# A change to a kernel

A Trainium2 kernel in raw Bass for eight cores. Each change is traced through the code before it is run; then its result is given, and at the end why.

## The inputs

From the reference program:

~~~python
D_MODEL = 1024
BATCH = 8
SEQ = 4096
DEPTH = 2
HEAD_DIM = 64
N_HEADS_A = 6
N_HEADS_C = 6
WIDTH_A = N_HEADS_A * HEAD_DIM
WIDTH_C = N_HEADS_C * HEAD_DIM
WIDTH_B = D_MODEL - WIDTH_A - WIDTH_C
POOL_WINDOWS = (2, 4, 8, 16)
N_POOL_GROUPS = len(POOL_WINDOWS)
POOL_GROUP_DIM = WIDTH_B // N_POOL_GROUPS
DILATED_CONFIGS = ((128, 1), (512, 4), (2048, 16))
GRID_W = 64
NA_ROWS_MAX = 8
NA_COLS = 16
D_FF = -(-(8 * D_MODEL) // (3 * 256)) * 256
PROJ_WIDTH = 3 * WIDTH_A + WIDTH_B + 3 * WIDTH_C
EPS = 1e-6
NEG = -1e30
def setup_inputs(seed: int = 0) -> dict:
    key = jax.random.key(seed)
    ks = jax.random.split(key, 16)
    f32 = jnp.float32
    nrm = lambda k, shape, sc: jax.random.normal(k, shape, f32) * sc
    return {
        "x": nrm(ks[0], (BATCH, SEQ, D_MODEL), 1.0),
        "c": nrm(ks[1], (BATCH, D_MODEL), 1.0),
        "w_ada": nrm(ks[2], (DEPTH, D_MODEL, 6 * D_MODEL), D_MODEL ** -0.5),
        "b_ada": nrm(ks[3], (DEPTH, 6 * D_MODEL), 0.02),
        "norm_mix": 1.0 + nrm(ks[4], (DEPTH, D_MODEL), 0.05),
        "w_in": nrm(ks[5], (DEPTH, D_MODEL, PROJ_WIDTH), D_MODEL ** -0.5),
        "norm_a_out": 1.0 + nrm(ks[6], (DEPTH, WIDTH_A), 0.05),
        "norm_c_out": 1.0 + nrm(ks[7], (DEPTH, WIDTH_C), 0.05),
        "w_pool": nrm(ks[8], (DEPTH, N_POOL_GROUPS, POOL_GROUP_DIM, POOL_GROUP_DIM), POOL_GROUP_DIM ** -0.5),
        "pool_scale": 1.0 + nrm(ks[9], (DEPTH, WIDTH_B), 0.1),
        "rpb": nrm(ks[10], (DEPTH, N_HEADS_C, 2 * NA_ROWS_MAX - 1, 2 * NA_COLS - 1), 0.1),
        "w_out": nrm(ks[11], (DEPTH, D_MODEL, D_MODEL), D_MODEL ** -0.5),
        "norm_ffn": 1.0 + nrm(ks[12], (DEPTH, D_MODEL), 0.05),
        "w_ffn_in": nrm(ks[13], (DEPTH, D_MODEL, 2 * D_FF), D_MODEL ** -0.5),
        "w_ffn_out": nrm(ks[14], (DEPTH, D_FF, D_MODEL), D_FF ** -0.5),
        "norm_final": 1.0 + nrm(ks[15], (D_MODEL,), 0.05),
    }
~~~

## The kernel

This version passes the check below. Parts that the changes do not touch are left out, as marked.

~~~python
import numpy as np
import concourse.bass as bass
import concourse.mybir as mybir
from concourse.bass_utils import run_bass_kernel_spmd
F32 = mybir.dt.float32
BF16 = mybir.dt.bfloat16
AF = mybir.ActivationFunctionType
ALU = mybir.AluOpType
S_ = 4096
D_ = 1024
DFF = 2816
NJ = DFF // 128
PW = 2560
EPS = 1e-6
NEGB = -30000.0
NCOL = 8 + 2 * 8
QK_COLS = (0, 128, 256, 384, 512, 640, 1408, 1536, 1664, 1792, 1920, 2048)
Q_SCALE = (0.125, 0.125, 0.125, 1.0, 1.0, 1.0, 0.125, 0.125, 0.125, 1.0, 1.0, 1.0)
def host_constants():
    j = np.arange(128)[:, None]
    c = np.arange(256)[None, :]
    rel = (c - 64) - j
# ... lines 23 to 48 left out
DIL = (1, 4, 16)
N_SEG = 53
SEG_BASE = (0, 17, 37)
def a_groups():
    return [(bi, d, c, g) for bi, d in enumerate(DIL) for c in range(d) for g in range((S_ // d) // 256)]
def block_span(d, b):
    n = S_ // d
    q0 = max(0, b * 128 - 64)
    q1 = min(n, b * 128 + 192)
    return q0, q1, q0 - (b * 128 - 64)
def seg_span(d, sg):
    if d == 16:
        return 0, 256
    return max(0, 256 * sg - 64), min(S_ // d, 256 * sg + 192)
def seg_index(bi, d, c, sg):
    return SEG_BASE[bi] + c * (1, 5, 1)[bi] + sg
# ... lines 65 to 78 left out
def closed_segments(d, g):
    if d == 16:
        return [0]
    return [g, g + 1] if g == S_ // d // 256 - 1 else [g]
def seg_done_wait(n):
    return (True, n + 1) if n < 17 else (False, n - 16)
# ... lines 85 to 121 left out
def pool_pieces(tt):
    out = []
    for b in range(max(0, 4 * tt - 1), min(32, 4 * tt + 5)):
        qa = max(128 * b - 8, 512 * tt)
        qb = min(128 * b + 136, 512 * tt + 512)
        out.append((b, qa - 512 * tt, qb - 512 * tt, qa - (128 * b - 8)))
    return out
def build_nc():
    nc = bass.Bass("TRN2", target_bir_lowering=False, dynamic_dma_scratch_size=2048)
    dt_in = lambda n, s, d=F32: nc.dram_tensor(n, s, d, kind="ExternalInput").ap()
# ... lines 132 to 146 left out
    y_out = nc.dram_tensor("y", [S_, D_], F32, kind="ExternalOutput").ap()
    dscr = lambda n, s, d: nc.dram_tensor(n, s, d, kind="Internal").ap()
    qk_scr = dscr("qk_scr", [12, 128, S_], BF16)
    v_scr = dscr("v_scr", [2, S_, 576], BF16)
    den_scr = dscr("den_scr", [2, 2, S_], F32)
    rec_scr = dscr("rec_scr", [2, 2, S_], F32)
    xs1 = dscr("xs1", [S_, D_], F32)
    wi_scr = dscr("wi_scr", [2, D_, 2 * DFF], BF16)
    win_scr = dscr("win_scr", [D_, PW], BF16)
    wo_scr = dscr("wo_scr", [2, DFF, D_], BF16)
    ada_scr = dscr("ada_scr", [6, D_], F32)
    mix_scr = dscr("mix_scr", [8, 128, S_], BF16)
    place = [(nc.sbuf_base + 63) // 64 * 64]
    def sb(name, shape, dt):
        n = 2 if dt == BF16 else 4
        for s in shape[1:]:
            n *= s
        t = nc.alloc_sbuf_tensor_at(name, shape, dt, offset=place[0])
        place[0] += (n + 63) // 64 * 64
        return t
    psall = nc.alloc_psum_tensor("psall", [128, 8 * 512], F32)
# ... lines 168 to 190 left out
    wst = sb("wst", [128, D_], F32)
    hf = sb("hf", [128, D_], F32)
    hb = [sb("hb%d" % i, [128, D_], BF16) for i in range(2)]
    band = sb("band_sb", [128, 3, 4, 144], F32)
    wpf = sb("wpf", [128, 2, 128], F32)
    wpb = sb("wpb", [128, 2, 128], BF16)
    xts = [sb("xt%d" % i, [128, 4, D_], F32) for i in range(2)]
    hTs = [sb("hT%d" % i, [128, 8, 512], BF16) for i in range(2)]
    qst = [sb("qst%d" % i, [128, 512], BF16) for i in range(4)]
    vst = [sb("vst%d" % i, [128, 4, 9, 64], BF16) for i in range(2)]
    utok = [sb("utok%d" % i, [128, 4, 256], F32) for i in range(3)]
    pd = [sb("pd%d" % i, [128, 512], BF16) for i in range(2)]
    pst = [sb("pst%d" % i, [128, 512], BF16) for i in range(2)]
    place[0] = stage0
    QT = [sb("QT%d" % i, [128, S_], BF16) for i in range(2)]
    KT = [sb("KT%d" % i, [128, S_], BF16) for i in range(2)]
    Vd = [sb("Vd%d" % i, [128, 32, 192], BF16) for i in range(3)]
    BA = sb("BA", [128, 3, 6, 512], BF16)
    EC = sb("EC", [128, 6, 23 * 64], BF16)
    ET = [sb("ET%d" % i, [128, 2, 512], BF16) for i in range(3)]
    PT = [sb("PT%d" % i, [128, 2, 512], BF16) for i in range(3)]
    mixst = sb("mixst", [128, S_], BF16)
    Rc = sb("Rc", [128, 64], F32)
    acc0 = sb("acc0", [128, 2, S_], F32)
    at_acc1 = place[0]
    acc = [acc0, sb("acc1", [128, 2, S_], F32)]
    place[0] = at_acc1
    rpst = [sb("rpst%d" % i, [128, 23 * 64], F32) for i in range(2)]
    cmk = sb("cmk", [128, 23 * 64], BF16)
    place[0] = stage0
    xt3s = [sb("xt3_%d" % i, [128, 4, D_], F32) for i in range(2)]
    mxs = [sb("mx%d" % i, [128, 8, 512], BF16) for i in range(2)]
    h2f = sb("h2f", [128, D_], F32)
    fot = [sb("fot%d" % i, [128, 512], F32) for i in range(2)]
    adaw3 = [sb("adaw3_%d" % i, [128, 512], F32) for i in range(2)]
    at_nfb = place[0]
    nfb = sb("nfb_sb", [128, D_], F32)
    place[0] = at_nfb
    adac3 = sb("adac3", [128, D_], F32)
    h2 = sb("h2", [128, 4, D_], BF16)
    hT3 = sb("hT3", [128, 8, 512], BF16)
    actb = sb("actb", [128, NJ, 512], BF16)
    wis = [sb("wis%d" % i, [128, 2, 8, 512], BF16) for i in range(2)]
    wosb = sb("wosb", [128, NJ, D_], BF16)
    sil = [sb("sil%d" % i, [128, 512], F32) for i in range(2)]
    osq = [sb("osq%d" % i, [128, 3, 512], BF16) for i in range(2)]
    ssqf = sb("ssqf", [128, 4], F32)
    rsf = sb("rsf", [128, 4], F32)
    rsm = sb("rsm", [128, 8], F32)
    sem = nc.alloc_semaphore
    s_stage = sem("stage_done")
    s_const = sem("const_pool")
# ... lines 243 to 268 left out
    s_qk, s_av = [sem("qk_in%d" % i) for i in range(2)], [sem("v_in%d" % i) for i in range(3)]
    s_sc, s_ex, s_pt, s_pv = sem("score_pe"), sem("exp_act"), sem("p_dve"), sem("pv_pe")
    s_sgA, s_sgD = sem("seg_act"), sem("seg_dve")
    s_cD, s_cO = sem("c_den_act"), sem("c_out_dve")
    s_den, s_rc, s_rec, s_ro, s_rb = sem("den_out"), sem("den_in"), sem("recip_dve"), sem("rec_out"), sem("rec_in")
    s_nrm, s_mxo = sem("norm_dve"), sem("mix_out")
    s_x3 = [[sem("x3_in%d_%d" % (i, s)) for s in range(4)] for i in range(2)]
    s_x3o = [[sem("x3_out%d_%d" % (i, s)) for s in range(4)] for i in range(2)]
# ... lines 277 to 288 left out
    AG, CG = a_groups(), c_groups()
    NA, NC = len(AG), len(CG)
    NG = 3 * NA + 3 * NC
    PAIR_BASE = [p * NA for p in range(3)] + [3 * NA + p * NC for p in range(4)]
    MIX_ROW = (0, 1, 2, 5, 6, 7)
    NP1 = 22 + 7 * 26 + 4
    def pair_of(i):
        p = i // NA if i < 3 * NA else 3 + (i - 3 * NA) // NC
        return p, i - PAIR_BASE[p]
    def tile_base(tt):
        return 0 if tt == 0 else 22 + 26 * (tt - 1)
    def v_base(tt):
        return tile_base(tt) + (14 if tt == 0 else 16)
    PROJ_AT = {4 + 2 * q: q for q in range(8)}
    SQ_AT = {4 * s + 7: s for s in range(4)}
    ADA0 = (G1, SC2, SH2, G2)
    ADA1 = (SC1, SH1, G1, SC2, SH2, G2)
    def quad_done(n):
        t, q = divmod(n, 6)
        return t * 22 + min(22, 4 * (q + 1))
    def proj_bank(tt, q):
        return 0 if tt == 0 and q % 2 == 1 else 4
    def sync_engine():
        e = nc.sync
        n_stage = 0
        def stage_end():
            nonlocal n_stage
            n_stage += 1
            e.drain().then_inc(s_stage, 1)
            e.wait_ge(s_stage, 5 * n_stage)
        e.dma_start(out=cols[:, :], in_=colpack).then_inc(s_cols, 16)
        n_aqk, n_cqk = 0, 0
        for l in range(2):
            x_src = x_in if l == 0 else xs1
            e.dma_start(out=wpf[:, :, :], in_=w_pool[l]).then_inc(s_wp, 16)
            def load_x(tt):
                if tt >= 2:
                    e.wait_ge(s_h, 4 * (l * 8 + tt - 1))
                e.dma_start(out=xts[tt % 2][:, :, :], in_=x_src[tt * 512:(tt + 1) * 512, :].rearrange("(s p) d -> p s d", p=128)).then_inc(s_x[tt % 2], 16)
# ... lines 328 to 340 left out
            else:
                load_x(0)
                e.dma_start(out=A1b[:, :], in_=ada_scr[0:1, :].broadcast_to([128, D_])).then_inc(s_a1in, 16)
                e.dma_start(out=sh1b[:, :], in_=ada_scr[1:2, :].broadcast_to([128, D_])).then_inc(s_a1in, 16)
                e.dma_start(out=nmb[0][:, :], in_=norms[1, 0]).then_inc(s_nm[0], 16)
                e.wait_ge(s_winc, 16 * 8)
# ... lines 347 to 351 left out
            if l == 1:
                for v, dst in ((2, g1b), (3, A2b), (4, sh2b), (5, g2b)):
                    e.dma_start(out=dst[:, :], in_=ada_scr[v:v + 1, :].broadcast_to([128, D_])).then_inc(s_a2in, 16)
            def load_wout(k):
                n = l * 8 + k
                if n > 0:
                    e.wait_ge(s_wout, n)
                e.dma_start(out=wst[:, :], in_=w_out[l, k * 128:(k + 1) * 128, :]).then_inc(s_wst, 16)
            def evicted(g):
                if g % 2 == 0:
                    e.wait_ge(s_evD, g // 2 + 1)
                else:
                    e.wait_ge(s_evA, (g + 1) // 2)
            def store_pool(tt, g):
                for ch in range(2):
                    evicted(l * NP1 + g + ch)
                    e.dma_start(out=mix_scr[3 + ch, :, tt * 512:(tt + 1) * 512], in_=pst[ch][:, :]).then_inc(s_pst[ch], 16)
# ... lines 369 to 387 left out
            for i in range(2):
                e.wait_ge(s_vst[i], 16 * 8 * (l + 1))
                e.wait_ge(s_pst[i], 16 * 8 * (l + 1))
            stage_end()
            def load_qk(p):
                qi, ki = (p, 3 + p) if p < 3 else (3 + p, 6 + p)
                if p >= 2:
                    e.wait_ge(s_sc, l * NG + PAIR_BASE[p - 1])
                e.dma_start(out=QT[p % 2][:, :], in_=qk_scr[qi]).then_inc(s_qk[p % 2], 16)
                e.dma_start(out=KT[p % 2][:, :], in_=qk_scr[ki]).then_inc(s_qk[p % 2], 16)
            def load_v(p, bi):
                d = DIL[bi]
                src = v_scr[0][:, p * 192:(p + 1) * 192].rearrange("(jb q r) f -> q r jb f", r=d, q=128)
                for r in range(d):
                    e.dma_start(out=Vd[bi][:, r * (32 // d):(r + 1) * (32 // d), :], in_=src[:, r, :, :]).then_inc(s_av[bi], 16)
            def load_vc(p):
                e.dma_start(out=Vd[p][:, :, :], in_=v_scr[1][:, p * 192:(p + 1) * 192].rearrange("(t q) f -> q t f", q=128)).then_inc(s_av[p], 16)
            def bounce(p):
                P = l * 6 + p
                sl = p % 2
                if p < 3:
                    e.wait_ge(s_sgA, 17 * (l * 3 + p + 1))
                    e.wait_ge(s_sgD, 36 * (l * 3 + p + 1))
                else:
                    e.wait_ge(s_cD, 8 * (l * 3 + p - 2))
                    e.wait_ge(s_cO, 8 * (l * 3 + p - 2))
                for h in range(2):
                    e.dma_start(out=den_scr[sl, h:h + 1, :].rearrange("h (a b) -> h a b", a=16),
                                in_=acc[sl][64 - 64 * h:65 - 64 * h, h, :].rearrange("p (a b) -> p a b", a=16)).then_inc(s_den, 16)
                e.wait_ge(s_den, 32 * (P + 1))
                e.dma_start(out=Rc[:, :], in_=den_scr[sl].rearrange("h (s w) -> (h s) w", w=64)).then_inc(s_rc, 16)
                e.wait_ge(s_rec, P + 1)
                e.dma_start(out=rec_scr[sl].rearrange("h (s w) -> (h s) w", w=64), in_=Rc[:, :]).then_inc(s_ro, 16)
                e.wait_ge(s_ro, 16 * (P + 1))
                for h in range(2):
                    e.dma_start(out=acc[sl][64 * h:64 * h + 64, 1 - h, :], in_=rec_scr[sl, h:h + 1, :].broadcast_to([64, S_])).then_inc(s_rb, 16)
            def store_mix(p):
                P = l * 6 + p
                for c in range(4):
                    e.wait_ge(s_nrm, 4 * P + c + 1)
                    e.dma_start(out=mix_scr[MIX_ROW[p], :, c * 1024:(c + 1) * 1024], in_=mixst[:, c * 1024:(c + 1) * 1024]).then_inc(s_mxo, 16)
            load_qk(0)
            load_v(0, 0)
            e.wait_ge(s_av[0], 16 * (l * 4 + 1))
            load_v(0, 1)
# ... lines 433 to 438 left out
            for p in range(6):
                if p > 0:
                    bounce(p - 1)
                    if p + 1 < 6:
                        load_qk(p + 1)
                if p < 3:
                    for bi in range(3):
                        e.wait_ge(s_pv, l * NG + PAIR_BASE[p] + 16 * (bi + 1))
                        if p < 2:
                            load_v(p + 1, bi)
                        else:
                            load_vc(bi)
                        if bi == 1 and p > 0:
                            store_mix(p - 1)
                else:
                    store_mix(p - 1)
            bounce(5)
            store_mix(5)
            e.wait_ge(s_mxo, 16 * 24 * (l + 1))
            stage_end()
            def load_quad(n):
                N = l * 48 + n
                if N >= 2:
                    e.wait_ge(s_fi, quad_done(N - 2))
                q = n % 6
                w = 512 if q < 5 else 256
                for gi in range(2):
                    e.dma_start(out=wis[N % 2][:, gi, :, 0:w], in_=wi_scr[l][:, gi * DFF + q * 512:gi * DFF + q * 512 + w].rearrange("(k p) c -> p k c", p=128)).then_inc(s_wi[N % 2], 16)
            def load_mix(tt):
                t = l * 8 + tt
                if t >= 2:
                    e.wait_ge(s_op, 8 * (t - 1))
                    e.wait_ge(s_osq, 2 * (t - 1))
                e.dma_start(out=mxs[t % 2][:, :, :], in_=mix_scr[:, :, tt * 512:(tt + 1) * 512].rearrange("k p n -> p k n")).then_inc(s_mx[t % 2], 16)
            def load_x3(tt):
                t = l * 8 + tt
                for s in range(4):
                    if t >= 2:
                        e.wait_ge(s_x3o[t % 2][s], 16 * (t // 2))
                    e.dma_start(out=xt3s[t % 2][:, s, :], in_=x_src[tt * 512 + s * 128:tt * 512 + (s + 1) * 128, :]).then_inc(s_x3[t % 2][s], 16)
            load_mix(0)
            load_x3(0)
            e.wait_ge(s_wic, 16 * 8 * (l + 1))
            load_quad(0)
            load_quad(1)
            e.wait_ge(s_woc, 16 * 4 * (l + 1))
            for part in range(2):
                e.dma_start(out=wosb[:, part * 11:(part + 1) * 11, :],
                            in_=wo_scr[l, part * 1408:(part + 1) * 1408, :].rearrange("(j p) n -> p j n", p=128)).then_inc(s_wo, 16)
            load_mix(1)
            load_x3(1)
            if l == 1:
                e.dma_start(out=nfb[:, :], in_=nfb_in).then_inc(s_nfb, 16)
            for tt in range(8):
                for q in range(2, 6):
                    load_quad(tt * 6 + q)
                if tt + 2 < 8:
                    load_mix(tt + 2)
                if tt + 1 < 8:
                    load_quad(tt * 6 + 6)
                    load_quad(tt * 6 + 7)
                if tt + 2 < 8:
                    load_x3(tt + 2)
            for i in range(2):
                for s in range(4):
                    e.wait_ge(s_x3o[i][s], 16 * 4 * (l + 1))
            stage_end()
    def tensor_engine():
        e = nc.tensor
        n_stage = 0
        def stage_end():
            nonlocal n_stage
            n_stage += 1
            e.drain().then_inc(s_stage, 1)
            e.wait_ge(s_stage, 5 * n_stage)
        e.wait_ge(s_const, 5)
        pt1 = pb[0].bitcast(BF16)
        for l in range(2):
# ... lines 517 to 521 left out
            def spread(v, hv):
                e.wait_ge(s_ap, 8 * (v + 1))
                if 2 * v + hv > 0:
                    e.wait_ge(s_ad, 2 * v + hv)
                e.matmul(pb[1], lhsT=onesf[:, :], rhs=adac[v % 2][:, hv * 512:(hv + 1) * 512], start=True, stop=True).then_inc(s_am, 1)
            def turn(tt, s):
                n = (l * 8 + tt) * 4 + s
                e.wait_ge(s_h, n + 1)
                if n > 0:
                    e.wait_ge(s_hT, n)
                for c in range(8):
                    mm = e.transpose(out=pt1[:, c * 128:(c + 1) * 128], in_=hb[n % 2][:, c * 128:(c + 1) * 128], identity=identb[:, :])
                mm.then_inc(s_tr, 1)
            def bank_free(g):
                if g >= 6:
                    G = l * NP1 + g - 6
                    if g % 2 == 0:
                        e.wait_ge(s_evD, G // 2 + 1)
                    else:
                        e.wait_ge(s_evA, (G + 1) // 2)
            def pooled(tt, g):
                G = l * NP1 + tile_base(min(tt + 1, 7))
# ... lines 544 to 557 left out
            def pool_linear(g):
                for ch in range(2):
                    bank_free(g + ch)
                    G = l * NP1 + g - 2 + ch if g == tile_base(8) + 2 else l * NP1 + g - 10 + ch
                    if ch == 0:
                        e.wait_ge(s_wpb, l + 1)
                        e.wait_ge(s_evD, G // 2 + 1)
                    else:
                        e.wait_ge(s_evA, (G + 1) // 2)
                    e.matmul(pb[2 + (g + ch) % 6], lhsT=wpb[:, ch, :], rhs=pd[ch][:, :], start=True, stop=True).then_inc(s_p1, 1)
# ... lines 568 to 613 left out
            def scores(i):
                p, gi = pair_of(i)
                T = l * NG + i
# ... lines 617 to 621 left out
                Q, K = QT[p % 2], KT[p % 2]
# ... lines 623 to 640 left out
            def values(i):
                p, gi = pair_of(i)
                T = l * NG + i
                e.wait_ge(s_pt, T + 1)
                if p < 3:
# ... lines 646 to 648 left out
                    for bb in range(2):
                        b = 2 * g + bb
                        for sg, qa, qb, opens, closes in block_pieces(d, b):
                            n = seg_index(bi, d, c, sg)
                            N = p * N_SEG + n
# ... lines 654 to 663 left out
                else:
# ... lines 665 to 673 left out
                    if opens and n >= 2:
                        e.wait_ge(s_cD, l * 24 + n - 1)
                        e.wait_ge(s_cO, l * 24 + n - 1)
                    bo, bd = pb[4 + 2 * (n % 2)], pb[5 + 2 * (n % 2)]
                    for bx, (m, off, runs) in enumerate(blocks):
# ... lines 679 to 681 left out
                        for hh, bank in enumerate((bo, bd)):
                            mm = e.matmul(bank[:, o:o + nr * 64], lhsT=Vd[pc][:, m, hh * 64:hh * 64 + 128],
                                          rhs=PT[i % 3][:, hh, off:off + nr * 64], start=first, stop=last, skip_group_check=True)
                mm.then_inc(s_pv, 1)
            scores(0)
            scores(1)
# ... lines 688 to 694 left out
            def row_sums(tt, mi):
                t = l * 8 + tt
                e.wait_ge(s_osq, 2 * t + mi + 1)
                if mi == 0 and tt > 0:
                    e.wait_ge(s_xo, 24 * t)
                if mi == 0 and l == 0 and tt >= 3:
                    e.wait_ge(s_ad3, 2 * min(6, tt - 2))
                for s in range(4):
                    for c in range(3):
                        mm = e.matmul(pb[6][:, (mi * 4 + s) * 2:(mi * 4 + s) * 2 + 2], lhsT=osq[mi][:, c, s * 128:(s + 1) * 128],
                                      rhs=onesb[:, 0:2], start=(c == 0), stop=(c == 2), skip_group_check=True)
                mm.then_inc(s_oss, 1)
            def proj(tt, q):
                t = l * 8 + tt
                s, nh = divmod(q, 2)
                G = t * 8 + q
                b = proj_bank(tt, q)
                if q == 0:
                    e.wait_ge(s_wout, 8 * (l + 1))
                    e.wait_ge(s_mx[t % 2], 16 * (t // 2 + 1))
                    if tt > 0:
                        e.wait_ge(s_fad, 8 * (t - 1))
                if tt > 0 and q > 0:
                    e.wait_ge(s_xo, 3 * G)
                if tt == 0 and q >= 2:
                    e.wait_ge(s_xo, 3 * (G - 1))
                for pq, ks in ((0, (0, 1, 2)), (1, (3, 4)), (2, (5, 6, 7))):
                    if q == 0 and pq == 2:
                        e.wait_ge(s_rm1, t + 1)
                    for k in ks:
                        mm = e.matmul(pb[b + pq], lhsT=mxs[t % 2][:, k, s * 128:(s + 1) * 128],
                                      rhs=wout_sb[:, k, nh * 512:(nh + 1) * 512], start=(k == ks[0]), stop=(k == ks[-1]))
                mm.then_inc(s_op, 1)
            def turn(tt, s):
                t = l * 8 + tt
                e.wait_ge(s_h2, 4 * t + s + 1)
                if 4 * t + s > 0:
                    e.wait_ge(s_hT3, 4 * t + s)
                for c in range(8):
                    mm = e.transpose(out=ptr[:, c * 128:(c + 1) * 128], in_=h2[:, s, c * 128:(c + 1) * 128], identity=identb[:, :])
                mm.then_inc(s_tr3, 1)
            def ffn_in(tt, j):
                t = l * 8 + tt
                n = t * 22 + j
                N = t * 6 + j // 4
                if j % 4 == 0:
                    e.wait_ge(s_wi[N % 2], 32 * (N // 2 + 1))
                if j == 0:
                    e.wait_ge(s_hT3, 4 * (t + 1))
                    e.wait_ge(s_xo, 24 * (t + 1))
                if n >= 2:
                    e.wait_ge(s_sil, n - 1)
                    e.wait_ge(s_act, n - 1)
                for gi in range(2):
                    for k in range(8):
                        mm = e.matmul(pb[(j % 2) * 2 + gi], lhsT=wis[N % 2][:, gi, k, (j % 4) * 128:(j % 4) * 128 + 128], rhs=hT3[:, k, :], start=(k == 0), stop=(k == 7))
                mm.then_inc(s_fi, 1)
            def ffn_out(tt, g):
# ... lines 753 to 765 left out
            def spread3(v, hv):
                e.wait_ge(s_ap3, 16 * (v + 1))
                if 2 * v + hv > 0:
                    e.wait_ge(s_ad3, 2 * v + hv)
                e.matmul(pb[6], lhsT=onesf[:, :], rhs=adac3[:, hv * 512:(hv + 1) * 512], start=True, stop=True).then_inc(s_am3, 1)
            row_sums(0, 0)
            row_sums(0, 1)
            for q in range(8):
                proj(0, q)
            for s in range(4):
                turn(0, s)
            for tt in range(8):
                for j in range(NJ):
                    ffn_in(tt, j)
                    if tt + 1 < 8:
                        if j == 1:
                            row_sums(tt + 1, 0)
                        if j == 2:
                            row_sums(tt + 1, 1)
                        if j in PROJ_AT:
                            proj(tt + 1, PROJ_AT[j])
                for g in range(8):
                    ffn_out(tt, g)
                    if tt + 1 < 8 and 1 <= g <= 4:
                        turn(tt + 1, g - 1)
                    if l == 0 and 1 <= tt <= 6 and g in (2, 4):
                        spread3(tt - 1, g // 2 - 1)
            stage_end()
    def scalar_engine():
        e = nc.scalar
        n_stage = 0
        def stage_end():
            nonlocal n_stage
            n_stage += 1
            e.drain().then_inc(s_stage, 1)
            e.wait_ge(s_stage, 5 * n_stage)
        e.wait_ge(s_cols, 16)
        e.activation(out=cact[:, :], in_=cols[:, 0:8], func=AF.Silu).then_inc(s_cact, 1)
        for l in range(2):
            cb = 8 + 8 * l
            def squares(tt, s):
                n = (l * 8 + tt) * 4 + s
                if s == 0:
                    e.wait_ge(s_x[tt % 2], 16 * (l * 4 + tt // 2 + 1))
                    if n > 0:
                        e.wait_ge(s_ms, l * 8 + tt)
                if n > 0:
                    e.wait_ge(s_sq, n)
                e.activation(out=junk[:, :], in_=xts[tt % 2][:, s, :], func=AF.Square, accum_out=ssq[:, s:s + 1]).then_inc(s_sq, 1)
            def root(tt):
                e.wait_ge(s_ms, l * 8 + tt + 1)
                e.activation(out=rs[:, :], in_=rs[:, :], func=AF.Sqrt).then_inc(s_rt, 1)
            def to_hT(tt, s):
                n = (l * 8 + tt) * 4 + s
                e.wait_ge(s_tr, n + 1)
                if tt >= 2 and s == 0:
                    e.wait_ge(s_p1, l * NP1 + tile_base(tt - 1))
                e.copy(out=hTs[tt % 2][:, :, s * 128:(s + 1) * 128], in_=pb[0].bitcast(BF16).rearrange("p (c n) -> p c n", c=8)).then_inc(s_hT, 1)
            def pool_evict(tt, gp, gl):
                G = l * NP1
                n = l * 8 + tt
                if gp is not None:
                    e.wait_ge(s_p1, G + gp + 2)
                    e.activation(out=pd[1][:, :], in_=pb[2 + (gp + 1) % 6], func=AF.Copy).then_inc(s_evA, 1)
                if gl is not None:
                    e.wait_ge(s_p1, G + gl + 2)
                    if n > 0:
                        e.wait_ge(s_pst[1], 16 * n)
                    e.activation(out=pst[1][:, :], in_=pb[2 + (gl + 1) % 6], func=AF.Copy, scale=cols[:, cb + 4:cb + 5]).then_inc(s_evA, 1)
# ... lines 835 to 839 left out
            for tt in range(8):
                t = l * 8 + tt
                g = tile_base(tt)
                G = l * NP1
# ... lines 844 to 871 left out
            def exps(i):
                p, gi = pair_of(i)
                T = l * NG + i
# ... lines 875 to 886 left out
            def evict(i):
                p, gi = pair_of(i)
                T = l * NG + i
                if p < 3:
                    bi, d, c, g = AG[gi]
                    if bi == 0:
                        e.wait_ge(s_pv, T + 1)
                        if g == 0 and p >= 2:
                            e.wait_ge(s_nrm, 4 * (l * 6 + p - 1))
                        if g == 0 and p == 1:
                            e.wait_ge(s_ecx, 6 * (l + 1))
                        for sg in closed_segments(d, g):
                            N = p * N_SEG + sg
                            q0, q1 = seg_span(d, sg)
                            bank = pb[4 + N % 3].rearrange("p (a q) -> p a q", a=2)
                            e.copy(out=acc[p % 2][:, :, q0:q1], in_=bank[:, :, 0:q1 - q0]).then_inc(s_sgA, 1)
                else:
                    t, _, _, _, closes = CG[gi]
                    if closes:
                        n = (p - 3) * 8 + t
                        e.wait_ge(s_pv, T + 1)
                        if t == 0:
                            e.wait_ge(s_nrm, 4 * (l * 6 + p - 1))
                        e.copy(out=acc[p % 2][:, 1, t * 512:(t + 1) * 512], in_=pb[5 + 2 * (n % 2)]).then_inc(s_cD, 1)
            def table(h):
                e.wait_ge(s_rp[h % 2], 16 * (l * 3 + h // 2 + 1))
                e.activation(out=EC[:, h, :], in_=rpst[h % 2][:, :], func=AF.Exp).then_inc(s_ecx, 1)
# ... lines 914 to 923 left out
            def mix_squares(tt, mi):
                t = l * 8 + tt
                e.wait_ge(s_mx[t % 2], 16 * (t // 2 + 1))
                if t > 0:
                    e.wait_ge(s_oss, 2 * t - 1 + mi)
                e.activation(out=osq[mi][:, :, :], in_=mxs[t % 2][:, 5 * mi:5 * mi + 3, :], func=AF.Square).then_inc(s_osq, 1)
            def mix_root(tt):
                t = l * 8 + tt
                e.wait_ge(s_rm1, t + 1)
                e.activation(out=rsm[:, :], in_=rsm[:, :], func=AF.Sqrt).then_inc(s_rm2, 1)
            def x_squares(tt, s):
                t = l * 8 + tt
                e.wait_ge(s_xo, 24 * t + 6 * (s + 1))
                if t > 0 and s == 0:
                    e.wait_ge(s_ms3, t)
                if 4 * t + s > 0:
                    e.wait_ge(s_sq3, 4 * t + s)
                e.activation(out=junk[:, :], in_=xt3s[t % 2][:, s, :], func=AF.Square, accum_out=ssq[:, s:s + 1]).then_inc(s_sq3, 1)
            def x_root(tt):
                t = l * 8 + tt
                e.wait_ge(s_ms3, t + 1)
                e.activation(out=rs[:, :], in_=rs[:, :], func=AF.Sqrt).then_inc(s_rt3, 1)
            def to_hT3(tt, s):
                t = l * 8 + tt
                e.wait_ge(s_tr3, 4 * t + s + 1)
                if t > 0:
                    e.wait_ge(s_fi, 22 * t)
                e.copy(out=hT3[:, :, s * 128:(s + 1) * 128], in_=pb[7].bitcast(BF16).rearrange("p (c n) -> p c n", c=8)).then_inc(s_hT3, 1)
            def silu(tt, j):
                J = (l * 8 + tt) * 22 + j
                e.wait_ge(s_fi, J + 1)
                if J >= 2:
                    e.wait_ge(s_act, J - 1)
                e.activation(out=sil[J % 2][:, :], in_=pb[(j % 2) * 2], func=AF.Silu).then_inc(s_sil, 1)
            def finish_row(tt, s):
# ... lines 959 to 961 left out
                if l == 1:
# ... lines 963 to 966 left out
                    if n >= 4:
                        e.wait_ge(s_msf, n - 3)
                    e.activation(out=junk[:, :], in_=xt3s[t % 2][:, s, :], func=AF.Square, accum_out=ssqf[:, s:s + 1]).then_inc(s_sqf, 1)
                    e.wait_ge(s_msf, n + 1)
                    e.activation(out=rsf[:, s:s + 1], in_=rsf[:, s:s + 1], func=AF.Sqrt).then_inc(s_rtf, 1)
                    e.wait_ge(s_y, n + 1)
                e.dma_start(out=x_dst[tt * 512 + s * 128:tt * 512 + (s + 1) * 128, :], in_=xt3s[t % 2][:, s, :]).then_inc(s_x3o[t % 2][s], 16)
            mix_squares(0, 0)
            mix_squares(0, 1)
# ... lines 976 to 1004 left out
    def vector_engine():
        e = nc.vector
        n_stage = 0
        def stage_end():
            nonlocal n_stage
            n_stage += 1
            e.drain().then_inc(s_stage, 1)
            e.wait_ge(s_stage, 5 * n_stage)
        e.wait_ge(s_cols, 16)
        e.wait_ge(s_cact, 1)
        for l in range(2):
# ... lines 1016 to 1041 left out
            def vector_half(v, hv):
                what = ADA0[v]
                hs = slice(hv * 512, (hv + 1) * 512)
                e.wait_ge(s_am, 2 * v + hv + 1)
                if what == SC2:
                    e.wait_ge(s_nm[1], 16)
                    e.scalar_tensor_tensor(out=A2b[:, hs], in0=pb[1], scalar=1.0, in1=nmb[1][:, hs], op0=ALU.add, op1=ALU.mult).then_inc(s_ad, 1)
                else:
                    dst = {G1: g1b, SH2: sh2b, G2: g2b}[what]
                    e.tensor_copy(out=dst[:, hs], in_=pb[1]).then_inc(s_ad, 1)
            def out_weight(k):
                n = l * 8 + k
                e.wait_ge(s_wst, 16 * (n + 1))
                if k == 0 and l == 0:
                    e.wait_ge(s_ad, 2)
                if k in (3, 4):
                    e.tensor_tensor(out=wout_sb[:, k, :], in0=wst[:, :], in1=g1b[:, :], op=ALU.mult).then_inc(s_wout, 1)
                else:
                    e.scalar_tensor_tensor(out=wout_sb[:, k, :], in0=wst[:, :], scalar=cols[:, cb + k:cb + k + 1], in1=g1b[:, :],
                                           op0=ALU.mult, op1=ALU.mult).then_inc(s_wout, 1)
            def mean(tt):
                t = l * 8 + tt
                e.wait_ge(s_sq, 4 * (t + 1))
                e.tensor_scalar(out=rs[:, :], in0=ssq[:, :], scalar1=1.0 / D_, scalar2=EPS, op0=ALU.mult, op1=ALU.add).then_inc(s_ms, 1)
            def h_row(tt, s):
                t = l * 8 + tt
                n = 4 * t + s
                if s == 0:
                    e.wait_ge(s_rt, t + 1)
                    e.reciprocal(out=rs[:, :], in_=rs[:, :]).then_inc(s_rs, 1)
                    e.wait_ge(s_rs, t + 1)
                if n > 0:
                    e.wait_ge(s_h, n)
                e.scalar_tensor_tensor(out=hf[:, :], in0=xts[tt % 2][:, s, :], scalar=rs[:, s:s + 1], in1=A1b[:, :], op0=ALU.mult, op1=ALU.mult).then_inc(s_hf, 1)
                e.wait_ge(s_hf, n + 1)
                if n >= 2:
                    e.wait_ge(s_tr, n - 1)
                e.tensor_tensor(out=hb[n % 2][:, :], in0=hf[:, :], in1=sh1b[:, :], op=ALU.add).then_inc(s_h, 1)
            def pool_evict(tt, gp, gl):
                G = l * NP1
                n = l * 8 + tt
                if gp is not None:
                    e.wait_ge(s_p1, G + gp + 1)
                    e.tensor_scalar(out=pd[0][:, :], in0=pb[2 + gp % 6], scalar1=1.0, scalar2=None, op0=ALU.mult).then_inc(s_evD, 1)
                if gl is not None:
                    e.wait_ge(s_p1, G + gl + 1)
                    if n > 0:
                        e.wait_ge(s_pst[0], 16 * n)
                    e.tensor_scalar(out=pst[0][:, :], in0=pb[2 + gl % 6], scalar1=cols[:, cb + 3:cb + 4], scalar2=None, op0=ALU.mult).then_inc(s_evD, 1)
# ... lines 1091 to 1093 left out
            for tt in range(8):
                t = l * 8 + tt
                g = tile_base(tt)
                G = l * NP1
# ... lines 1098 to 1131 left out
            pool_evict(7, tile_base(8), tile_base(8) + 2)
            stage_end()
            def weigh(i):
                p, gi = pair_of(i)
                T = l * NG + i
                e.wait_ge(s_ex, T + 1)
                if T >= 3:
                    e.wait_ge(s_pv, T - 2)
                E, W = ET[i % 3], PT[i % 3]
                if p < 3:
# ... lines 1142 to 1158 left out
            def evict(i):
                p, gi = pair_of(i)
                T = l * NG + i
                if p < 3:
                    bi, d, c, g = AG[gi]
                    if bi > 0:
                        e.wait_ge(s_pv, T + 1)
                        if gi == 16:
                            e.wait_ge(s_sgA, 17 * (l * 3 + p + 1))
                        if gi == 32:
                            e.wait_ge(s_sgD, 36 * (l * 3 + p) + 20)
                        for sg in closed_segments(d, g):
                            n = seg_index(bi, d, c, sg)
                            q0, q1 = seg_span(d, sg)
                            bank = pb[4 + (p * N_SEG + n) % 3].rearrange("p (a q) -> p a q", a=2)
                            dst = acc[p % 2][:, :, c + d * q0:c + d * (q1 - 1) + 1:d]
                            e.tensor_tensor(out=dst, in0=bank[:, :, 0:q1 - q0], in1=dst, op=ALU.add).then_inc(s_sgD, 1)
                else:
                    t, _, _, _, closes = CG[gi]
                    if closes:
                        n = (p - 3) * 8 + t
                        e.wait_ge(s_pv, T + 1)
                        e.tensor_scalar(out=acc[p % 2][:, 0, t * 512:(t + 1) * 512], in0=pb[4 + 2 * (n % 2)], scalar1=1.0, scalar2=None, op0=ALU.mult).then_inc(s_cO, 1)
            def invert(p):
                P = l * 6 + p
                e.wait_ge(s_rc, 16 * (P + 1))
                e.reciprocal(out=Rc[:, :], in_=Rc[:, :]).then_inc(s_rec, 1)
            def normalise(p, c):
                P = l * 6 + p
                if c == 0:
                    e.wait_ge(s_rb, 32 * (P + 1))
                    if p >= 3:
                        e.wait_ge(s_cO, 8 * (l * 3 + p - 2))
                    if P > 0:
                        e.wait_ge(s_mxo, 16 * 4 * P)
                ts = slice(c * 1024, (c + 1) * 1024)
                e.tensor_tensor(out=mixst[:, ts], in0=acc[p % 2][:, 0, ts], in1=acc[p % 2][:, 1, ts], op=ALU.mult).then_inc(s_nrm, 1)
            def table(h):
                e.wait_ge(s_ecx, l * 6 + h + 1)
                if h == 0:
                    e.wait_ge(s_cm, 16 * (l + 1))
                e.tensor_tensor(out=EC[:, h, :], in0=EC[:, h, :], in1=cmk[:, :], op=ALU.mult).then_inc(s_ec, 1)
            weigh(0)
            weigh(1)
            for i in range(2, NG):
                p, gi = pair_of(i)
                weigh(i)
                evict(i - 2)
                if 22 <= i < 46 and i % 4 == 2:
                    table((i - 22) // 4)
                if p > 0 and gi == 14:
                    invert(p - 1)
                if p > 0 and gi in (27, 30, 33, 36):
                    normalise(p - 1, (gi - 27) // 3)
            evict(NG - 2)
            evict(NG - 1)
            invert(5)
            for c in range(4):
                normalise(5, c)
            stage_end()
            def mix_rstd(tt):
                t = l * 8 + tt
                e.wait_ge(s_oss, 2 * (t + 1))
                e.tensor_scalar(out=rsm[:, :], in0=pb[6][:, 0:16].rearrange("p (a q) -> p a q", q=2)[:, :, 0], scalar1=1.0 / 384.0, scalar2=EPS,
                                op0=ALU.mult, op1=ALU.add).then_inc(s_rm1, 1)
            def proj(tt, q):
                t = l * 8 + tt
                xt = xt3s[t % 2]
                if q == 0:
                    e.wait_ge(s_rm2, t + 1)
                    e.reciprocal(out=rsm[:, :], in_=rsm[:, :]).then_inc(s_rm3, 1)
                    e.wait_ge(s_rm3, t + 1)
                s, nh = divmod(q, 2)
                if nh == 0:
                    e.wait_ge(s_x3[t % 2][s], 16 * (t // 2 + 1))
                G = t * 8 + q
                b = proj_bank(tt, q)
                xs = xt[:, s, nh * 512:(nh + 1) * 512]
                e.wait_ge(s_op, G + 1)
                e.scalar_tensor_tensor(out=xs, in0=pb[b], scalar=rsm[:, s:s + 1], in1=xs, op0=ALU.mult, op1=ALU.add).then_inc(s_xo, 1)
                e.wait_ge(s_xo, 3 * G + 1)
                e.tensor_tensor(out=xs, in0=pb[b + 1], in1=xs, op=ALU.add).then_inc(s_xo, 1)
                e.wait_ge(s_xo, 3 * G + 2)
                e.scalar_tensor_tensor(out=xs, in0=pb[b + 2], scalar=rsm[:, 4 + s:5 + s], in1=xs, op0=ALU.mult, op1=ALU.add).then_inc(s_xo, 1)
            def x_mean(tt):
                t = l * 8 + tt
                e.wait_ge(s_sq3, 4 * (t + 1))
                e.tensor_scalar(out=rs[:, :], in0=ssq[:, :], scalar1=1.0 / D_, scalar2=EPS, op0=ALU.mult, op1=ALU.add).then_inc(s_ms3, 1)
            def h2_row(tt, s):
                t = l * 8 + tt
                n = 4 * t + s
                if s == 0:
                    e.wait_ge(s_rt3, t + 1)
                    e.reciprocal(out=rs[:, :], in_=rs[:, :]).then_inc(s_rs3, 1)
                    e.wait_ge(s_rs3, t + 1)
                if n >= 1:
                    e.wait_ge(s_h2, n)
                e.scalar_tensor_tensor(out=h2f[:, :], in0=xt3s[t % 2][:, s, :], scalar=rs[:, s:s + 1], in1=A2b[:, :], op0=ALU.mult, op1=ALU.mult).then_inc(s_h2f, 1)
                e.wait_ge(s_h2f, n + 1)
                if t > 0:
                    e.wait_ge(s_tr3, n - 3)
                e.tensor_tensor(out=h2[:, s, :], in0=h2f[:, :], in1=sh2b[:, :], op=ALU.add).then_inc(s_h2, 1)
            def gated(tt, j):
                J = (l * 8 + tt) * 22 + j
                e.wait_ge(s_sil, J + 1)
                if j == 0 and tt > 0:
                    e.wait_ge(s_fo, 8 * (l * 8 + tt))
                e.tensor_tensor(out=actb[:, j, :], in0=pb[(j % 2) * 2 + 1], in1=sil[J % 2][:, :], op=ALU.mult).then_inc(s_act, 1)
            def ffn_add(tt, g):
                t = l * 8 + tt
                s, nh = divmod(g, 2)
                xs = xt3s[t % 2][:, s, nh * 512:(nh + 1) * 512]
                n = 8 * t + g
                e.wait_ge(s_fo, n + 1)
                if n >= 2:
                    e.wait_ge(s_fad, n - 1)
                e.tensor_tensor(out=fot[n % 2][:, :], in0=pb[4 + g % 2], in1=g2b[:, nh * 512:(nh + 1) * 512], op=ALU.mult).then_inc(s_fog, 1)
                e.wait_ge(s_fog, n + 1)
                e.tensor_tensor(out=xs, in0=fot[n % 2][:, :], in1=xs, op=ALU.add).then_inc(s_fad, 1)
            def last_norm(tt, s):
                n = tt * 4 + s
                xt = xt3s[tt % 2]
                e.wait_ge(s_sqf, n + 1)
                e.tensor_scalar(out=rsf[:, s:s + 1], in0=ssqf[:, s:s + 1], scalar1=1.0 / D_, scalar2=EPS, op0=ALU.mult, op1=ALU.add).then_inc(s_msf, 1)
                e.wait_ge(s_rtf, n + 1)
                e.reciprocal(out=rsf[:, s:s + 1], in_=rsf[:, s:s + 1]).then_inc(s_rsf, 1)
                e.wait_ge(s_rsf, n + 1)
                e.scalar_tensor_tensor(out=xt[:, s, :], in0=xt[:, s, :], scalar=rsf[:, s:s + 1], in1=nfb[:, :], op0=ALU.mult, op1=ALU.mult).then_inc(s_y, 1)
# ... lines 1287 to 1312 left out
    def gpsimd_engine():
        e = nc.gpsimd
        n_stage = 0
        def stage_end():
            nonlocal n_stage
            n_stage += 1
            e.drain().then_inc(s_stage, 1)
            e.wait_ge(s_stage, 5 * n_stage)
# ... lines 1321 to 1333 left out
            def load_ada(n):
                v, k = divmod(n, 8)
                what = ADA0[v]
                if n >= 3:
                    e.wait_ge(s_ap, n - 2)
                e.dma_start(out=adaw[n % 3][:, :], in_=w_ada[0, k * 128:(k + 1) * 128, what * D_:(what + 1) * D_]).then_inc(s_aw[n % 3], 16)
# ... lines 1340 to 1374 left out
                def load_ada3(n):
                    v, kh = divmod(n, 16)
                    k, hv = divmod(kh, 2)
                    c0 = ADA1[v] * D_ + hv * 512
                    if n >= 2:
                        e.wait_ge(s_ap3, n - 1)
                    e.dma_start(out=adaw3[n % 2][:, :], in_=w_ada[1, k * 128:(k + 1) * 128, c0:c0 + 512]).then_inc(s_aw3[n % 2], 16)
# ... lines 1382 to 1421 left out
_CONST = None
def _prep_inputs(x, c, w_ada, b_ada, norm_mix, w_in, norm_a_out, norm_c_out, w_pool, pool_scale, rpb, w_out,
                 norm_ffn, w_ffn_in, w_ffn_out, norm_final):
    global _CONST
    if _CONST is None:
        _CONST = host_constants()
# ... lines 1428 to 1459 left out
def kernel(**inputs):
    in_maps = _prep_inputs(**inputs)
    nc = build_nc()
    res = run_bass_kernel_spmd(nc, in_maps, core_ids=list(range(8)))
    return np.stack([np.asarray(res.results[b]["y"], dtype=np.float32) for b in range(8)], axis=0)
~~~

## The check

Each version is built for the chip and then run in the instruction-level simulator with its race detector on. The run must end, and the outputs must be finite and agree with the reference within bounds. A version can fail by a data race, a semaphore race, a deadlock, NaN or inf, wrong values, a read of memory that it has not written, or a refusal by the build. The simulator fills memory that was never written with NaN and refuses most reads of bytes that still belong to an earlier tile. The race detector takes semaphore waits and drains, with what follows from them, as order. Queue order serves between TensorE's matmuls and transposes, except in the row-tile case below; on another engine it does not order a compute instruction's write after an earlier compute instruction's read, whatever the distance. It also counts as data races, when nothing orders them, two engines on one PSUM bank and 32-partition quadrant, reads included; two matmuls from different row tiles of one tiling mode into one bank and quadrant; and two Pool instructions in which different Q7 cores both read or both write the same 16 partitions, the cores being counted from each operand's start partition. A wait on an engine's compute instruction covers its earlier compute instructions. Most reads of SBUF or PSUM bytes last written under another tensor's name are refused, padding included.

## Change 1, to the kernel above

~~~diff
--- before.py
+++ after.py
@@ -202,10 +202,11 @@
     pd = [sb("pd%d" % i, [128, 512], BF16) for i in range(2)]
     pst = [sb("pst%d" % i, [128, 512], BF16) for i in range(2)]
     place[0] = stage0
-    QT = [sb("QT%d" % i, [128, S_], BF16) for i in range(2)]
-    KT = [sb("KT%d" % i, [128, S_], BF16) for i in range(2)]
-    Vd = [sb("Vd%d" % i, [128, 32, 192], BF16) for i in range(3)]
+    QT0, KT0 = sb("QT0", [128, S_], BF16), sb("KT0", [128, S_], BF16)
+    Vd = [sb("Vd%d" % i, [128, 32, 192], BF16) for i in range(2)]
     BA = sb("BA", [128, 3, 6, 512], BF16)
+    QT, KT = [QT0, sb("QT1", [128, S_], BF16)], [KT0, sb("KT1", [128, S_], BF16)]
+    Vd = Vd + [sb("Vd2", [128, 32, 192], BF16)]
     EC = sb("EC", [128, 6, 23 * 64], BF16)
     ET = [sb("ET%d" % i, [128, 2, 512], BF16) for i in range(3)]
     PT = [sb("PT%d" % i, [128, 2, 512], BF16) for i in range(3)]
@@ -218,7 +219,9 @@
     rpst = [sb("rpst%d" % i, [128, 23 * 64], F32) for i in range(2)]
     cmk = sb("cmk", [128, 23 * 64], BF16)
     place[0] = stage0
-    xt3s = [sb("xt3_%d" % i, [128, 4, D_], F32) for i in range(2)]
+    xt3_0 = sb("xt3_0", [128, 4, D_], F32)
+    wis = [sb("wis%d" % i, [128, 2, 8, 512], BF16) for i in range(2)]
+    xt3s = [xt3_0, sb("xt3_1", [128, 4, D_], F32)]
     mxs = [sb("mx%d" % i, [128, 8, 512], BF16) for i in range(2)]
     h2f = sb("h2f", [128, D_], F32)
     fot = [sb("fot%d" % i, [128, 512], F32) for i in range(2)]
@@ -230,7 +233,6 @@
     h2 = sb("h2", [128, 4, D_], BF16)
     hT3 = sb("hT3", [128, 8, 512], BF16)
     actb = sb("actb", [128, NJ, 512], BF16)
-    wis = [sb("wis%d" % i, [128, 2, 8, 512], BF16) for i in range(2)]
     wosb = sb("wosb", [128, NJ, D_], BF16)
     sil = [sb("sil%d" % i, [128, 512], F32) for i in range(2)]
     osq = [sb("osq%d" % i, [128, 3, 512], BF16) for i in range(2)]
@@ -402,25 +404,31 @@
                     e.dma_start(out=Vd[bi][:, r * (32 // d):(r + 1) * (32 // d), :], in_=src[:, r, :, :]).then_inc(s_av[bi], 16)
             def load_vc(p):
                 e.dma_start(out=Vd[p][:, :, :], in_=v_scr[1][:, p * 192:(p + 1) * 192].rearrange("(t q) f -> q t f", q=128)).then_inc(s_av[p], 16)
-            def bounce(p):
-                P = l * 6 + p
+            def bounce(p, hf=0):
+                B = l * 7 + p + hf
                 sl = p % 2
+                w = 64 if p < 5 else 32
+                ws = slice(w * hf, w * hf + w)
+                q = slice(0, S_) if p < 5 else slice(hf * S_ // 2, (hf + 1) * S_ // 2)
                 if p < 3:
                     e.wait_ge(s_sgA, 17 * (l * 3 + p + 1))
                     e.wait_ge(s_sgD, 36 * (l * 3 + p + 1))
                 else:
-                    e.wait_ge(s_cD, 8 * (l * 3 + p - 2))
-                    e.wait_ge(s_cO, 8 * (l * 3 + p - 2))
+                    done = 8 * (l * 3 + p - 2) - (4 if p == 5 and hf == 0 else 0)
+                    e.wait_ge(s_cD, done)
+                    e.wait_ge(s_cO, done)
                 for h in range(2):
-                    e.dma_start(out=den_scr[sl, h:h + 1, :].rearrange("h (a b) -> h a b", a=16),
-                                in_=acc[sl][64 - 64 * h:65 - 64 * h, h, :].rearrange("p (a b) -> p a b", a=16)).then_inc(s_den, 16)
-                e.wait_ge(s_den, 32 * (P + 1))
-                e.dma_start(out=Rc[:, :], in_=den_scr[sl].rearrange("h (s w) -> (h s) w", w=64)).then_inc(s_rc, 16)
-                e.wait_ge(s_rec, P + 1)
-                e.dma_start(out=rec_scr[sl].rearrange("h (s w) -> (h s) w", w=64), in_=Rc[:, :]).then_inc(s_ro, 16)
-                e.wait_ge(s_ro, 16 * (P + 1))
+                    e.dma_start(out=den_scr[sl, h:h + 1, q].rearrange("h (a b) -> h a b", a=16),
+                                in_=acc[sl][64 - 64 * h:65 - 64 * h, h, q].rearrange("p (a b) -> p a b", a=16)).then_inc(s_den, 16)
+                e.wait_ge(s_den, 32 * (B + 1))
                 for h in range(2):
-                    e.dma_start(out=acc[sl][64 * h:64 * h + 64, 1 - h, :], in_=rec_scr[sl, h:h + 1, :].broadcast_to([64, S_])).then_inc(s_rb, 16)
+                    e.dma_start(out=Rc[64 * h:64 * h + 64, ws], in_=den_scr[sl, h, q].rearrange("(s w) -> s w", w=w)).then_inc(s_rc, 16)
+                e.wait_ge(s_rec, B + 1)
+                for h in range(2):
+                    e.dma_start(out=rec_scr[sl, h, q].rearrange("(s w) -> s w", w=w), in_=Rc[64 * h:64 * h + 64, ws]).then_inc(s_ro, 16)
+                e.wait_ge(s_ro, 32 * (B + 1))
+                for h in range(2):
+                    e.dma_start(out=acc[sl][64 * h:64 * h + 64, 1 - h, q], in_=rec_scr[sl, h:h + 1, q].broadcast_to([64, S_ if p < 5 else S_ // 2])).then_inc(s_rb, 16)
             def store_mix(p):
                 P = l * 6 + p
                 for c in range(4):
@@ -450,12 +458,8 @@
                             load_vc(bi)
                         if bi == 1 and p > 0:
                             store_mix(p - 1)
-                else:
+                elif p < 5:
                     store_mix(p - 1)
-            bounce(5)
-            store_mix(5)
-            e.wait_ge(s_mxo, 16 * 24 * (l + 1))
-            stage_end()
             def load_quad(n):
                 N = l * 48 + n
                 if N >= 2:
@@ -476,17 +480,24 @@
                     if t >= 2:
                         e.wait_ge(s_x3o[t % 2][s], 16 * (t // 2))
                     e.dma_start(out=xt3s[t % 2][:, s, :], in_=x_src[tt * 512 + s * 128:tt * 512 + (s + 1) * 128, :]).then_inc(s_x3[t % 2][s], 16)
-            load_mix(0)
+            e.wait_ge(s_pv, l * NG + PAIR_BASE[5])
             load_x3(0)
             e.wait_ge(s_wic, 16 * 8 * (l + 1))
             load_quad(0)
             load_quad(1)
+            store_mix(4)
+            bounce(5, 0)
+            bounce(5, 1)
+            store_mix(5)
+            e.wait_ge(s_mxo, 16 * 24 * (l + 1))
+            stage_end()
+            load_mix(0)
+            load_mix(1)
+            load_x3(1)
             e.wait_ge(s_woc, 16 * 4 * (l + 1))
             for part in range(2):
                 e.dma_start(out=wosb[:, part * 11:(part + 1) * 11, :],
                             in_=wo_scr[l, part * 1408:(part + 1) * 1408, :].rearrange("(j p) n -> p j n", p=128)).then_inc(s_wo, 16)
-            load_mix(1)
-            load_x3(1)
             if l == 1:
                 e.dma_start(out=nfb[:, :], in_=nfb_in).then_inc(s_nfb, 16)
             for tt in range(8):
@@ -778,9 +789,9 @@
                 for j in range(NJ):
                     ffn_in(tt, j)
                     if tt + 1 < 8:
-                        if j == 1:
+                        if j == 2:
                             row_sums(tt + 1, 0)
-                        if j == 2:
+                        if j == 3:
                             row_sums(tt + 1, 1)
                         if j in PROJ_AT:
                             proj(tt + 1, PROJ_AT[j])
@@ -1179,18 +1190,19 @@
                         n = (p - 3) * 8 + t
                         e.wait_ge(s_pv, T + 1)
                         e.tensor_scalar(out=acc[p % 2][:, 0, t * 512:(t + 1) * 512], in0=pb[4 + 2 * (n % 2)], scalar1=1.0, scalar2=None, op0=ALU.mult).then_inc(s_cO, 1)
-            def invert(p):
-                P = l * 6 + p
-                e.wait_ge(s_rc, 16 * (P + 1))
-                e.reciprocal(out=Rc[:, :], in_=Rc[:, :]).then_inc(s_rec, 1)
+            def invert(p, hf=0):
+                B = l * 7 + p + hf
+                ws = slice(0, 64) if p < 5 else slice(32 * hf, 32 * hf + 32)
+                e.wait_ge(s_rc, 32 * (B + 1))
+                e.reciprocal(out=Rc[:, ws], in_=Rc[:, ws]).then_inc(s_rec, 1)
             def normalise(p, c):
                 P = l * 6 + p
-                if c == 0:
-                    e.wait_ge(s_rb, 32 * (P + 1))
+                if c == 0 or p == 5 and c == 2:
+                    e.wait_ge(s_rb, 32 * (l * 7 + p + c // 2 + 1))
                     if p >= 3:
-                        e.wait_ge(s_cO, 8 * (l * 3 + p - 2))
-                    if P > 0:
-                        e.wait_ge(s_mxo, 16 * 4 * P)
+                        e.wait_ge(s_cO, 8 * (l * 3 + p - 2) - (4 if p == 5 and c == 0 else 0))
+                if c == 0 and P > 0:
+                    e.wait_ge(s_mxo, 16 * 4 * P)
                 ts = slice(c * 1024, (c + 1) * 1024)
                 e.tensor_tensor(out=mixst[:, ts], in0=acc[p % 2][:, 0, ts], in1=acc[p % 2][:, 1, ts], op=ALU.mult).then_inc(s_nrm, 1)
             def table(h):
@@ -1208,13 +1220,19 @@
                     table((i - 22) // 4)
                 if p > 0 and gi == 14:
                     invert(p - 1)
-                if p > 0 and gi in (27, 30, 33, 36):
+                if p == 5 and gi == 36:
+                    invert(5, 0)
+                if p == 5 and gi in (22, 24, 26, 28):
+                    normalise(4, (gi - 22) // 2)
+                if 0 < p < 5 and gi in (27, 30, 33, 36):
                     normalise(p - 1, (gi - 27) // 3)
             evict(NG - 2)
             evict(NG - 1)
-            invert(5)
-            for c in range(4):
-                normalise(5, c)
+            normalise(5, 0)
+            normalise(5, 1)
+            invert(5, 1)
+            normalise(5, 2)
+            normalise(5, 3)
             stage_end()
             def mix_rstd(tt):
                 t = l * 8 + tt
~~~

### Trace

1. The hunks in order.
 - Phase-2 layout: QT0, KT0, Vd0, Vd1, BA, then QT1, KT1, Vd2, EC.
 - Phase-3 layout: xt3_0, wis0, wis1, xt3_1, then mxs; the later wis line goes.
 - `bounce(p, hf)`: pair 5 is split into halves. Rc loads and stores become two DMAs; B = l*7+p+hf replaces P.
 - The p loop skips `store_mix(4)`; the closing bounce, store and stage_end move.
 - Sync issues load_x3(0) and load_quad(0), (1) before the stage barrier, after `s_pv >= l*NG+PAIR_BASE[5]`. Then come store_mix(4), both half bounces, store_mix(5) and stage_end. load_mix(1) and load_x3(1) move ahead of wosb.
 - PE: row_sums moves from j 1, 2 to j 2, 3.
 - Vector: invert, normalise and their places for pairs 4 and 5.

2. Bytes from stage0.
 - Phase 2: QT0 0–8192, KT0 –16384, Vd0 –28672, Vd1 –40960, BA (3*6*512*2 = 18432) –59392, QT1 –67584, KT1 –75776, Vd2 –88064. EC starts at 88064, as before (4*8192+3*12288+18432).
 - Phase 3: xt3_0 0–16384, wis0 –32768, wis1 –49152, xt3_1 –65536. The sums do not grow.

3. Do the early loads overwrite live bytes?
 - xt3_0 covers QT0 and KT0. wis0 covers Vd0 and part of Vd1. wis1 covers the rest of Vd1 and BA up to 49152.
 - Pair 5 reads QT[1] and KT[1]. `load_vc(p)` puts group p in Vd[p], and `Vd[pc]` is indexed per C pair; the line setting pc is left out. Three C pairs over three buffers give pair 5 Vd2, which lies beyond 49152.
 - The wait means every values() before pair 5 has finished, and a wait on a PE instruction covers earlier ones, so the scores of pair 4 on QT0 are read out.
 - The line using BA is in a left-out part. An A-pair weigh precedes its s_pt, which values waited for, so BA reads in weigh, exps or scores are ordered too.
 - xt3_1 (BA tail, QT1) is loaded only after stage_end. Closed by the s_pv wait and the barrier.

4. Are the loads' own waits satisfiable and counts right?
 - l=0: t=0 and N=0, 1 wait for nothing.
 - l=1: load_x3(0) has t=8 and needs s_x3o 64, which sync waited for at the end of layer 0; that also covers xs1. load_quad(0) needs quad_done(46) = 174 and load_quad(1) needs 176; layer 0 gives 176.
 - Readers still wait on s_x3 and s_wi with unchanged totals.
 - s_wic is now awaited before the phase-2 barrier. Its incrementing lines are in gpsimd_engine, left out, and no printed line places them after the barrier.

5. Bounce counts.
 - Each bounce adds 32 to s_den, 32 to s_rc, 1 to s_rec, 32 to s_ro and 32 to s_rb, seven times a layer. Waits use 32*(B+1) and B+1.
 - l=0: p=0 gives 32 and p=4 gives 160; (5,0) gives 192 and (5,1) gives 224. l=1, p=0: B=7 gives 256.
 - normalise: p=4, c=0 waits s_rb 32*(l*7+5). p=5, c=0 gives l*7+6 and c=2 gives l*7+7. All match.
 - Can the increments of (5,1) satisfy the wait for (5,0)? Its rb DMAs follow s_rec of invert(5,1), which vector issues after normalise(5,0) passed its wait. s_rc is likewise held behind the previous s_rec. No ambiguity.

6. Shapes and halves.
 - w=64: 4096/64 = 64 rows into Rc[64h:64h+64, 0:64]. Half: 2048/32 = 64 rows into columns 0:32 or 32:64. den uses a=16, b=128 on 2048. The rb broadcast is [64, 2048] against acc[..., q]. These are plain DMAs between SBUF and DRAM; legal.
 - Only written Rc columns are inverted.
 - normalise c=0, 1 covers 0–2047 and c=2, 3 covers 2048–4095, matching the halves.

7. Does half 0 touch columns still being evicted?
 - done = 8*(3l+3)-4 on both s_cD and s_cO, so t=0..3 (columns 0–2047) are written. t=4..7 write 2048 and above.
 - rb overwrites the denominators only after s_den. DRAM scratch halves are disjoint.
 - The older pair in slot 1 is pair 3; its rb reads preceded normalise(3) on vector, which precedes invert(5,0), and s_rec carries that to sync. Disjoint or ordered throughout.

8. Removed waits and mixst.
 - store_mix(4) now comes before bounce(5,0). normalise(4) at gi 22 waits s_mxo 64*(6l+4), which is store_mix(3), issued at p=4. normalise(5,0) waits 64*(6l+5), which is store_mix(4). The final wait is still 24 stores a layer.

9. Is there a cycle round vector's new blocking points?
 - invert(4) at gi 14 needs bounce(4), which needs pair 4's last evicts; vector does those at gi 0 and 1. normalise(4) runs at gi 22–28, so sync passes store_mix(4).
 - invert(5,0) at gi 36 needs t=3 closed; vector has evicted up to gi 34. c_groups is left out. Suppose each of 64 query rows sees 8 key rows in 2-row blocks: four or five blocks a row, about 36 row-runs per t, five groups of eight. That gives 40 groups, with t=3 closing near gi 19. The passing code's gi 36 already needs at least 37. Scalar has the same groups available without further vector work.
 - normalise(5,0), after evict(NG-1), waits for rb(5,0), whose s_rec is already given. invert(5,1) then waits for all eight t, evicted. Sync's order (5,0), (5,1), store_mix(5) agrees. No cycle on the printed lines.

10. row_sums later.
 - PE is now ffn_in(2), rows 0, ffn_in(3), rows 1, ffn_in(4), proj 0. ffn_in(3) needs gated(1) and silu(1). mix_rstd and mix_root would have to stand right after j=0 to block it; their call lines are left out.
 - proj(0) still follows, and its pq 2 waits s_rm1 before writing bank 6, so the vector read of that bank stays separate. The waits of rows 0 on s_xo and s_ad3 still cover rows 1.

11. Phase-3 order on sync: load_mix(0) follows the s_mxo wait and stage_end. load_mix(1) and load_x3(1) at l=1 need s_op 64, s_osq 16 and s_x3o 64, all from layer 0. Stage counts stay at one per former place.

12. The riskiest new access is the wis1 and xt3_0 prefetch into BA, Vd and QT0 while pair 5 runs. `e.wait_ge(s_pv, l * NG + PAIR_BASE[5])` closes it, together with the reordered layout. What is left is unseen: where s_wic is raised, and where mix_rstd is called. No fault follows from the printed lines, so the version is expected to pass.

Verdict before the run: it passes the check (chance of passing: 82 in 100).

### Result

The version passed the check. It also gave the right result on a Trainium2 chip.

## Why change 1 passed

A near version deadlocked:

~~~text
DeadlockException: Deadlock detected!
simulate(): machine quiescent with 5 timeline(s) still parked — deadlock:
  Core 0: DVE waits for SP, SP waits for DVE.
  Core 0: DVE is stuck at I-30331 (EventSemaphore, just before kernel.py:1197): den_in (Sem187) is 160 and must be >= 192. SP I-722 (DMACopy, kernel.py:425) would add 16, but comes 11 instructions after I-711, where SP is stuck; 17 more instructions would add to it.
  Core 0: SP is stuck at I-711 (EventSemaphore, just before kernel.py:436): norm_dve (Sem191) is 17 and must be >= 18. DVE I-30333 (TensorTensor, kernel.py:1207) would add 1, but comes 2 instructions after I-30331, where DVE is stuck; 30 more instructions would add to it.
[cut]
~~~

From that version to this one:

~~~diff
--- before.py
+++ after.py
@@ -1221,7 +1221,9 @@
                 if p > 0 and gi == 14:
                     invert(p - 1)
-                if p == 5 and gi == NC - 10:
+                if p == 5 and gi == 36:
                     invert(5, 0)
-                if p > 0 and gi in (27, 30, 33, 36):
+                if p == 5 and gi in (22, 24, 26, 28):
+                    normalise(4, (gi - 22) // 2)
+                if 0 < p < 5 and gi in (27, 30, 33, 36):
                     normalise(p - 1, (gi - 27) // 3)
             evict(NG - 2)
~~~

The place that could most easily break is the ring between Vector and sync in pair 5. Sync runs `store_mix(4)` before `bounce(5, 0)`, so every `s_nrm` count of pair 4 must be given before sync loads `Rc` for the first half. Vector's `invert(5, 0)` waits for exactly that load. `normalise(4, c)` must therefore stand ahead of `invert(5, 0)` in Vector's program. `if p == 5 and gi in (22, 24, 26, 28):` puts all four before `if p == 5 and gi == 36:`.

The near version had `if p == 5 and gi == NC - 10:` with pair 4's normalise at 27, 30, 33 and 36. Its message fits. norm_dve 17 is 4*4+1, so only `normalise(4, 0)` had run and sync's second wait needs 18. den_in 160 is 32*5, while `invert(5, 0)` needs 192. The missing TensorTensor is two instructions behind the stuck wait, with only the reciprocal between, so both likely fell at gi 30 and NC is likely 40. The missing load is 11 instructions behind sync's stuck wait, as `store_mix(4)` and the start of `bounce(5, 0)` count out.

The deciding rule comes from code and message: an engine parked on a wait reaches none of its later instructions. The Trainium skill's page on PSUM calls the Vector queue strict FIFO.

The trace in hindsight. The forecast was right. Step 9 decided it: "normalise(4) runs at gi 22–28, so sync passes store_mix(4)", then `invert(5, 0)` at gi 36; step 8 had set `store_mix(4)` ahead of `bounce(5,0)`. Step 12 ranked the prefetch as riskiest, and step 3 closed that soundly.

Recounted: EC at 88064, `quad_done(46)` 174, s_rc 192 and 224, s_mxo 64*(6l+4).

Step 9's "40 groups, with t=3 closing near gi 19" was a guess, since c_groups is left out; the message makes 40 likely, and the pass shows t=3 closes in time. Steps 3, 4 and 10 rested on the unseen `pc`, s_wic and mix_rstd lines; the pass settles those doubts for the simulator.

To carry over. When a change moves a store or a bounce on one queue, list that queue's waits in order and check that the engine giving those counts issues each one before any wait of its own that needs a later instruction of that queue.
